# A change to a kernel

A Trainium2 kernel in Tile for eight cores. Each change is traced through the code before it is run; then its result is given, and at the end why.

## The inputs

From the reference program:

~~~python
D_MODEL = 2048
BATCH = 1
SEQ = 256
DEPTH = 1
CHUNK = 64
N_META = 16
D_MIX = D_MODEL
D_POOL = D_MIX // 2
POOL_WINDOWS = (2, 4, 8, 16)
N_POOL_GROUPS = len(POOL_WINDOWS)
POOL_GROUP = D_POOL // N_POOL_GROUPS
D_ATT = D_MIX - D_POOL
HEAD_DIM = 128
N_HEADS = D_ATT // HEAD_DIM
D_IN = D_POOL + 3 * D_ATT + N_HEADS
D_FF = ((8 * D_MODEL // 3 + 255) // 256) * 256
Q_BLOCK = 128
EPS = 1e-6
kernel_name = "hymba_pool_fox_macaron_block"
_drawn_inputs = setup_float32
def setup_float32(seed: int = 0) -> dict:
    key = jax.random.key(0)
    ks = jax.random.split(key, 20)
    f32 = jnp.float32
    def nrm(k, shape, s):
        return jax.random.normal(k, shape, f32) * s
    def gain(k, shape):
        return 1.0 + 0.05 * jax.random.normal(k, shape, f32)
    return {
        "x": jax.random.normal(ks[0], (BATCH, SEQ, D_MODEL), f32),
        "meta_tokens": nrm(ks[1], (N_META, D_MODEL), 1.0),
        "ffn1_norm": gain(ks[2], (DEPTH, D_MODEL)),
        "ffn1_w_gate": nrm(ks[3], (DEPTH, D_MODEL, D_FF), D_MODEL ** -0.5),
        "ffn1_w_up": nrm(ks[4], (DEPTH, D_MODEL, D_FF), D_MODEL ** -0.5),
        "ffn1_w_down": nrm(ks[5], (DEPTH, D_FF, D_MODEL), D_FF ** -0.5),
        "mix_norm": gain(ks[6], (DEPTH, D_MODEL)),
        "w_in": nrm(ks[7], (DEPTH, D_MODEL, D_IN), D_MODEL ** -0.5),
        "b_forget": jax.random.uniform(ks[8], (DEPTH, N_HEADS), f32, minval=1.0, maxval=5.0),
        "q_norm": gain(ks[9], (DEPTH, HEAD_DIM)),
        "k_norm": gain(ks[10], (DEPTH, HEAD_DIM)),
        "pool_w": nrm(ks[11], (DEPTH, N_POOL_GROUPS, POOL_GROUP, POOL_GROUP), POOL_GROUP ** -0.5),
        "pool_scale": 1.0 + 0.1 * jax.random.normal(ks[12], (DEPTH, D_POOL), f32),
        "w_out": nrm(ks[13], (DEPTH, D_MIX, D_MODEL), D_MIX ** -0.5),
        "ffn2_norm": gain(ks[14], (DEPTH, D_MODEL)),
        "ffn2_w_gate": nrm(ks[15], (DEPTH, D_MODEL, D_FF), D_MODEL ** -0.5),
        "ffn2_w_up": nrm(ks[16], (DEPTH, D_MODEL, D_FF), D_MODEL ** -0.5),
        "ffn2_w_down": nrm(ks[17], (DEPTH, D_FF, D_MODEL), D_FF ** -0.5),
    }
def setup_float32(seed=0):
    import zlib
    import numpy as np
    out = dict(_drawn_inputs(seed))
    spreads = {}
    factors = {'q_norm': 6.121, 'k_norm': 6.045, 'ffn2_norm': 3.357}
    for name, (base, spread) in spreads.items():
        noise = np.random.default_rng([zlib.crc32(name.encode()), seed]).standard_normal(out[name].shape)
        drawn = base * np.exp(spread * noise) if base else spread * noise
        out[name] = __import__('jax').numpy.asarray(drawn.astype(out[name].dtype))
    for name, factor in factors.items():
        out[name] = (out[name] * factor).astype(out[name].dtype)
    return out
def setup_inputs():
    return {k: jnp.asarray(v).astype(jnp.bfloat16) for k, v in setup_float32(0).items()}
~~~

## The kernel

This version passes the check below. Parts that the changes do not touch are left out, as marked.

~~~python
import ml_dtypes
import numpy as np
import concourse.bass as bass
import concourse.tile as tile
from concourse import masks, mybir
BF = mybir.dt.bfloat16
F32 = mybir.dt.float32
AF = mybir.ActivationFunctionType
OP = mybir.AluOpType
ET = mybir.EngineType
CORES = ("core_a", "core_b", "hbm")
GROUPS = [list(range(8))]
D = 2048
T = 272
NM = 16
S = 256
FF = 704
EPS = 1e-6
BIG = 1e30
KT = 16
HO = (0, 144)
HW = (144, 128)
LN_EXP = "natural_log_exp_and_others"
SILU = "silu_and_others"
def input_shard_spec():
    return {
# ... lines 27 to 32 left out
        "w_out": (None, None, CORES),
    }
def _tables():
    bf = ml_dtypes.bfloat16
    q = np.arange(128)[:, None]
    k = np.arange(T)[None, :]
    mask = np.zeros((128, 144 + T), np.float32)
# ... lines 40 to 46 stand in the diff
            t = j + NM
            full[core, t - w + 1 : t + 1, j] += 1.0 / w
            full[core, t, j] -= 1.0
# ... lines 50 to 55 stand in the diff
    band[:, 0:16, 2] = full[:, 128:144, 128:256]
    band[:, :, 3] = full[:, 144:272, 128:256]
    return mask.astype(bf), band.astype(bf), sel
def kernel(tc, ins, outs):
    nc = tc.nc
    with tc.manual_schedule(engines={ET.PE, ET.Activation, ET.DVE, ET.SP}):
        _body(tc, nc, ins, outs[0])
def _body(tc, nc, ins, out):
    pe, dve, act, pool, sp = nc.tensor, nc.vector, nc.scalar, nc.gpsimd, nc.sync
    pid = sp.partition_id()
    mask, band, sel = _tables()
    d_mask = nc.inline_tensor(mask, name="mask_tab")
    d_band = nc.inline_tensor(band, name="band_tab")
    d_sel = nc.inline_tensor(sel, name="sel_tab")
    SYNC = mybir.DependencyInfo(mybir.DependencyClass.Sync, mybir.DependencyReason.DATA)
    last = []
    def wload(o, i, after=None, depth=3, q=None):
        x = (q or sp).dma_start(out=o, in_=i)
        if depth and len(last) >= depth:
            tc.add_manual_dep(x.ins, last[-depth].ins.name, SYNC, reason="pace")
        if after is not None:
            tc.add_manual_dep(x.ins, after.ins.name, SYNC, reason="turn")
        last.append(x)
    def sload(o, i):
        sp.dma_start(out=o, in_=i)
    with (
        tc.sbuf_pool(name="sb", bufs=1) as sb,
        tc.sbuf_pool(name="wk", bufs=2) as wk,
        tc.psum_pool(name="ps", bufs=6) as ps,
        tc.psum_pool(name="pt", bufs=2) as pt,
    ):
        xrow = sb.tile([128, 2, D], BF, name="xrow", tag="late")
        xmeta = sb.tile([16, D], BF, name="xmeta", tag="lateh")
        nrm = sb.tile([16, 128], BF, name="nrm")
        xv = ins["x"][0].rearrange("(b p) d -> p b d", p=128)
        def load_x(c, q=None):
            cs = slice(c * 512, c * 512 + 512)
            wload(xrow[:, :, cs], xv[:, :, cs], depth=0, q=q)
        load_x(0, act)
# ... lines 95 to 102 stand in the diff
        ones = sb.tile([128, 128], BF, name="ones")
        dve.memset(ones[:], 1.0)
        onesf = sb.tile([128, 128], F32, name="onesf")
# ... lines 106 to 112 stand in the diff
        sq1 = sb.tile([128, 9], BF, name="sq1")
        dve.memset(sq1[:], 0.0)
        dve.memset(sq1[:, 8:9], 1.0)
        gu = {}
        def gu_tiles(n):
            gu[n] = [sb.tile([128, 4, 2 * FF], BF, name=f"{n}_gu{c}", tag=f"wgu{c}") for c in range(4)]
            g = ins[n + "_w_gate"][0].rearrange("(k p) f -> p k f", p=128)
            u = ins[n + "_w_up"][0].rearrange("(k p) f -> p k f", p=128)
            return g, u
        g1_, u1_ = gu_tiles("ffn1")
        def load_gu(n, gv, uv, c, grp, depth):
            t = gu[n][c]
            kd = slice(c * 4, c * 4 + 4)
            if grp == 0:
                wload(t[:, :, 320:FF], gv[:, kd, 320:FF], depth=depth)
                wload(t[:, :, FF + 320 :], uv[:, kd, 320:FF], depth=depth)
            else:
                wload(t[:, :, FF : FF + 320], uv[:, kd, 0:320], depth=depth)
                wload(t[:, :, 0:320], gv[:, kd, 0:320], depth=depth)
        load_x(1)
        load_gu("ffn1", g1_, u1_, 0, 0, 0)
# ... lines 134 to 145 left out
        for c in range(2, 4):
            load_gu("ffn1", g1_, u1_, c, 1, 0)
        rows = sb.tile([16, 128], BF, name="rows")
        dve.memset(rows[:], 0.0)
        sload(rows[0:2, :], ins["mix_norm"][0, bass.ds(pid * 256, 256)].rearrange("(m p) -> m p", p=128))
        sload(rows[2:4, :], ins["ffn2_norm"][0, bass.ds(pid * 256, 256)].rearrange("(m p) -> m p", p=128))
        sload(rows[4:5, :], ins["q_norm"][:, :])
        sload(rows[5:6, :], ins["k_norm"][:, :])
        sload(rows[8:16, :], ins["pool_scale"][0].rearrange("(k p) -> k p", p=128))
        wd1 = sb.tile([128, 5, D], BF, name="wd1", tag="wd1")
        wd1h = sb.tile([64, D], BF, name="wd1h", tag="wd1h")
        wd1v = ins["ffn1_w_down"][0]
        wload(wd1h[:], wd1v[640:704])
        for j in (3, 4, 0, 1, 2):
            wload(wd1[:, j], wd1v[j * 128 : j * 128 + 128])
# ... lines 161 to 165 left out
        def load_dn(n, tiles):
            w = ins[n + "_w_down"][0].rearrange("(r f) c -> f r c", r=8)
            for j in range(5):
                wload(tiles[0][:, j], w[j * 128 : j * 128 + 128])
# ... lines 170 to 176 stand in the diff
        bandt = sb.tile([128, 4, 128], BF, name="bandt")
        sload(bandt[:], d_band[bass.ds(pid, 1), :, :, :].rearrange("o p b t -> p (o b) t"))
# ... lines 179 to 185 stand in the diff
        pe.transpose(p0[:], nrm[:], ident[0:16, 0:16])
        dve.tensor_copy(gT[:], p0[:])
        xT = sb.tile([128, KT, T], BF, name="xT", tag="xT")
        p0 = pt.tile([128, KT, 16], BF, name="pmeta", tag="t")
        for k in range(KT):
            pe.transpose(p0[:, k, :], xmeta[:, k * 128 : k * 128 + 128], ident[0:16, 0:16])
# ... lines 192 to 197 stand in the diff
                pe.transpose(p[:, 128:256], xrow[:, 1, ks], ident)
                warmup(fill)
                if k % 2 == 0:
                    dve.tensor_scalar(xT[:, k, 16:], p[:], gT[:, k : k + 1], None, op0=OP.mult)
                else:
                    act.activation(xT[:, k, 16:], p[:], AF.Copy, scale=gT[:, k : k + 1])
# ... lines 204 to 207 left out
        colA = [gcol(3), gcol(4), ucol(2), ucol(3), ucol(4)]
        accA = []
        def mm_chunk(c, ks=range(4)):
            for k in (c * 4 + i for i in ks):
# ... lines 212 to 239 stand in the diff
            dg = wk.tile([128, 128], F32, name="dg", tag=("z", "rr", "sc")[idx], bufs=1)
            dve.tensor_scalar(dg[0:n_, 0:n_], ident[0:n_, 0:n_], ssq[0:n_, idx : idx + 1], None, op0=OP.mult)
            pe.matmul(prb[:, col : col + n_], onesf[0:n_, :], dg[0:n_, 0:n_], start=True, stop=True)
        dve.tensor_copy(rb1[:], prb[:])
        mm_chunk(3, range(1, 4))
        lo, hi = slice(0, 64), slice(64, 128)
        def proj(n, col, rhs, W, ks=range(KT), p=None):
            if p is None:
                p = ps.tile([128, W], F32, name="pgu", tag="acc")
            for k in ks:
                pe.matmul(p[:], gu[n][k // 4][:, k % 4, col : col + 128], rhs(k), start=k == ks_first, stop=k == ks_last)
            return p
        ks_first, ks_last = 0, KT - 1
        def sw(cc, dst, src, sem):
# ... lines 254 to 260 stand in the diff
            o = side * 4352 + (m * 1152 if h == 0 else 2304 + m * 1024)
            return hidr[:, o : o + 8 * HW[h]].rearrange("p (r t) -> p r t", r=8)
        hgA = sb.tile([128, 2, 8, 144], BF, name="hgA")
        hgB = sb.tile([128, 2, 8, 128], BF, name="hgB")
        hgh = (hgA, hgB)
        stA = sb.tile([72, 144], F32, name="stA")
        stB = sb.tile([72, 128], F32, name="stB")
        sth = (stA, stB)
        class Glu:
            def __init__(self, cc, rb, W, off, sems, nm):
                self.cc, self.rb, self.W, self.off, self.sems, self.nm = cc, rb, W, off, sems, nm
# ... lines 272 to 274 left out
            def _u(self, i):
                if i not in self.u:
                    self.u[i] = wk.tile([128, self.W], BF, name=f"u{self.nm}", tag="u", bufs=7)
                return self.u[i]
            def gate(self, i, p):
                self.g[i] = wk.tile([128, self.W], BF, name=f"g{self.nm}", tag="g", bufs=4)
                dve.tensor_tensor(self.g[i][:], p[:], self.rb[:], op=OP.mult)
            def up(self, i, p):
                dve.tensor_tensor(self._u(i)[hi], p[lo], self.rb[lo], op=OP.mult)
                dve.tensor_tensor(self._u(i + 1)[lo], p[hi], self.rb[hi], op=OP.mult)
            def mixed(self, p):
                self.g[5] = wk.tile([128, self.W], BF, name=f"gh{self.nm}", tag="gh", bufs=2)
                dve.tensor_tensor(self.g[5][lo], p[lo], self.rb[lo], op=OP.mult)
                dve.tensor_tensor(self._u(0)[lo], p[hi], self.rb[hi], op=OP.mult)
            def make(self, i, o):
                n_ = 128 if i < 5 else 64
                s1 = wk.tile([128, self.W], BF, name="s1", tag="s1")
                act.activation(s1[0:n_], self.g[i][0:n_], AF.Silu)
                dve.tensor_tensor(o[0:n_], s1[0:n_], self.u[i][0:n_], op=OP.mult)
            def send(self, i):
                n_ = 128 if i < 5 else 64
                hm = wk.tile([128, self.W], BF, name="hm", tag="hm", bufs=3)
                self.make(i, hm)
# ... lines 298 to 304 stand in the diff
        gc = sb.tile([128, 16], F32, name="gc")
        gqk = sb.tile([128, 1], F32, name="gqk")
        bcol = sb.tile([128, 1], F32, name="bcol")
        wi = sb.tile([128, 4, KT, 128], BF, name="wi", tag="late")
        wid = ins["w_in"][0].rearrange("(k p) f -> p k f", p=128)
        hm1 = sb.tile([128, 6, T], BF, name="hm1")
        with tc.collective(replica_groups=GROUPS, shared_outs=[hidr[:], hidh[:], hgA[:], hgB[:], stA[:], stB[:]], sems=12) as cc:
            sems = cc.sems
            x1 = lambda k: xT[:, k, :]
            G = Glu(cc, rb1, T, 0, None, "1")
# ... lines 315 to 321 left out
            G.mixed(proj("ffn1", gcol(-1), x1, T))
            G.make(5, hm1[:, 5, :])
            G.up(0, proj("ffn1", ucol(0), x1, T))
            G.gate(0, proj("ffn1", gcol(0), x1, T))
            G.make(0, hm1[:, 0, :])
            for m in range(2):
                ms = slice(m * 128, m * 128 + 128)
                p = pt.tile([128, T], BF, name="ptx", tag="t")
                pe.transpose(p[:, 0:16], xslm[:, ms], ident[0:16, 0:16])
                pe.transpose(p[:, 16:144], xsl[:, 0, ms], ident)
                pe.transpose(p[:, 144:272], xsl[:, 1, ms], ident)
                act.copy(h0T[:, m, :], p[:])
            G.up(1, proj("ffn1", ucol(1), x1, T))
            G.gate(1, proj("ffn1", gcol(1), x1, T))
            G.make(1, hm1[:, 1, :])
# ... lines 337 to 342 stand in the diff
                    wload(wi[:, c, k8], wid[:, k8, bass.ds(pid * 128 + col, 128)])
# ... lines 344 to 354 stand in the diff
                banks = [ps.tile([128, nb, W], F32, name=f"pd{h}{m}", tag="acc") for _ in range(0, 8, nb)]
                snd = xchg(0, h, m)
                full = (3, 4, 0, 1, 2)
                def one(d, j):
                    o = banks[d // nb][:, d % nb, :]
                    col = slice(d * 256 + m * 128, d * 256 + m * 128 + 128)
                    final = d % nb == nb - 1 or d == 7
                    if j < 5:
                        pe.matmul(o, wd1[:, j, col], hm1[:, j, cs], start=False, stop=final and j == full[-1])
                    else:
                        pe.matmul(o, wd1h[:, col], hm1[0:64, 5, cs], start=d % nb == 0, stop=False)
                def evac(b):
                    lo_, hi_ = b * nb, min(8, b * nb + nb)
                    src = banks[b][:, 0 : hi_ - lo_, :]
                    if b == 1:
                        act.copy(snd[:, lo_:hi_], src)
                    else:
                        dve.tensor_copy(snd[:, lo_:hi_], src)
                for d in range(8):
                    one(d, 5)
                if (h, m) == (0, 0):
                    for part in (full[0:4], full[4:]):
                        for d in range(8):
                            for j in part:
                                one(d, j)
                    for b in range(len(banks)):
                        evac(b)
                else:
                    for b in range(len(banks)):
                        for d in range(b * nb, min(8, b * nb + nb)):
# ... lines 385 to 390 stand in the diff
                cc.wait_inc(sem, inc, acquire=[dst])
            def sum1(h, m):
                p = pt.tile([128, HW[h]], F32, name="psum1", tag="t")
                rcv = xchg(1, h, m)
                for r in range(8):
                    pe.matmul(p[:], ident, rcv[:, r, :], start=r == 0, stop=r == 7)
# ... lines 397 to 406 stand in the diff
                for m in range(2):
                    pe.matmul(p[:], wf[:, m, :], hgs[:, m, cs], start=m == 0, stop=False)
                for m in range(2):
                    pe.matmul(p[:], sq1[:], sqs[:, m, cs], start=False, stop=m == 1)
                sts = wk.tile([9, HW[h]], F32, name="sts", tag="sts")
                act.copy(sts[:], p[:])
                inc = cc.remote_dma_broadcast_einops(sth[h][:], sts[:], remote_sem=sems[8 + 3 * h], repeat="R p f -> S (R p) f")
                cc.wait_inc(sems[8 + 3 * h], inc, acquire=[sth[h][:]])
                return cc.last_trigger
            down1(0, 0)
            down1(0, 1)
# ... lines 418 to 435 stand in the diff
            cum = sb.tile([128, T], F32, name="cum")
            vp = sb.tile([128, 3, 2, 128], BF, name="vp")
            ex = sb.tile([128, 64, 128], BF, name="ex", tag="wd1")
# ... lines 439 to 454 stand in the diff
                rb = sb.tile([128, W], F32, name=f"rb2{h}")
                act.activation(rb[:], p[:, 0, :], AF.Ln, scale=1.0 / D, bias=epst[:, 0:1])
                act.activation(rb[:], rb[:], AF.Exp, scale=-0.5)
                rb2[h] = rb
                fl = wk.tile([128, W], F32, name="fl", tag="fl", bufs=1)
                dve.tensor_tensor(fl[:], p[:, 1, :], rb[:], op=OP.mult)
                return fl
            def forget(h, fl):
                W = HW[h]
                cs = slice(HO[h], HO[h] + W)
                fa = wk.tile([128, W], F32, name="fa", tag="fa", bufs=1)
                act.activation(fa[:], fl[:], AF.Abs, bias=bcol[:, 0:1])
                act.activation(fa[:], fa[:], AF.Exp, scale=-1.0)
# ... lines 468 to 473 stand in the diff
                nk = 144 if h == 0 else T
                mk = maskt[:, 0:144] if h == 0 else maskt[:, 144:]
                bias = sb.tile([128, nk], F32, name=f"bias{h}")
# ... lines 477 to 500 stand in the diff
                t = wk.tile([128, 2, W], BF, name="vpT", tag="vpT")
                dve.tensor_tensor(t[:], zz[h, 1][:], rb2[h][:].unsqueeze(1).to_broadcast([128, 2, W]), op=OP.mult)
                return t
            def vp2(h, t):
                p = pt.tile([128, 4, 128], BF, name="pvt", tag="t")
                for c in range(2):
                    pe.transpose(p[:, c, :], t[:, c, 0:128], ident)
                    if h == 0:
                        pe.transpose(p[0:16, 2 + c, :], t[:, c, 128:144], ident)
                act.copy(vp[:, 2 * h], p[:, 0:2])
                if h == 0:
                    act.copy(vp[0:16, 1], p[0:16, 2:4])
            def pooled(h):
                p = pt.tile([128, 128], F32, name="ppool", tag="t")
                if h == 0:
                    pe.matmul(p[:], vp[:, 0, 1, :], bandt[:, 0], start=True, stop=False)
                    pe.matmul(p[:], vp[0:16, 1, 1, :], bandt[0:16, 1], start=False, stop=True)
                else:
                    pe.matmul(p[:], vp[0:16, 1, 1, :], bandt[0:16, 2], start=True, stop=False)
                    pe.matmul(p[:], vp[:, 2, 1, :], bandt[:, 3], start=False, stop=True)
                po = wk.tile([128, 128], BF, name="pooled", tag="pooled")
                act.copy(po[:], p[:])
                sw(cc2, mixr[:, h, 0], po[:], s2[h])
            def score(h, qn, bias):
# ... lines 525 to 530 left out
                pr = wk.tile([128, T], F32, name="pr", tag="pr", bufs=1)
                sm = wk.tile([128, 1], F32, name="sm", tag="sm")
                act.activation(pr[:, 0:nk], sc[:, 0:nk], AF.Exp, bias=mx[:, 0:1], scale=-1.0, accum_out=sm[:, 0:1])
                dve.reciprocal(sm[:], sm[:])
                pb_ = wk.tile([128, T], BF, name="prb", tag="prb")
                dve.tensor_scalar(pb_[:, 0:nk], pr[:, 0:nk], sm[:, 0:1], None, op0=OP.mult)
                return pb_
            def probT(h, pb_):
                p = pt.tile([128, 3, 128], BF, name="ppt", tag="t")
                t = wk.tile([128, 3, 128], BF, name="prT", tag="prT")
                pe.transpose(p[:, 0, :], pb_[:, 0:128], ident)
                if h == 1:
                    pe.transpose(p[:, 1, :], pb_[:, 144:272], ident)
                pe.transpose(p[0:16, 2, :], pb_[:, 128:144], ident)
                dve.tensor_copy(t[:, 0 : 1 + h], p[:, 0 : 1 + h])
                act.copy(t[0:16, 2], p[0:16, 2])
                return t
            def attend(h, t):
                p = pt.tile([128, 128], F32, name="po", tag="t")
                pe.matmul(p[:], vp[:, 0, 0, :], t[:, 0], start=True, stop=False)
                if h == 1:
                    pe.matmul(p[:], vp[:, 2, 0, :], t[:, 1], start=False, stop=False)
                pe.matmul(p[:], vp[0:16, 1, 0, :], t[0:16, 2], start=False, stop=True)
# ... lines 554 to 618 stand in the diff
                for m in range(2):
                    pe.matmul(p[:], ones[:, 0:1], sq2[:, m, cs], start=m == 0, stop=m == 1)
                sts = wk.tile([1, 128], F32, name="sts2", tag="sts2")
                act.copy(sts[:], p[:])
                inc = cc2.remote_dma_broadcast_einops(st2[:, h], sts[:], remote_sem=s2[6 + 3 * h], repeat="R p f -> S (R p) f")
                cc2.wait_inc(s2[6 + 3 * h], inc, acquire=[st2[:, h]])
            def rstd3(h):
                rb = sb.tile([128, 128], F32, name=f"rb3{h}")
                p = pt.tile([128, 128], F32, name="prs2", tag="t")
                pe.matmul(p[:], onesf[0:8, :], st2[:, h], start=True, stop=True)
# ... lines 629 to 640 stand in the diff
            load_dn("ffn2", wd2)
            wout(0, 0, 1)
# ... lines 643 to 653 stand in the diff
            fin2(1, 1)
            stat2(1)
        fin = sb.tile([128, 2, 8, 256], BF, name="fin", tag="xT")
        with tc.collective(replica_groups=GROUPS, shared_outs=[hidr[:], hidh[:], fin[:]], sems=14) as cc3:
            s3 = cc3.sems
            rstd3(0)
            identf = sb.tile([128, 128], F32, name="identf")
            dve.tensor_copy(identf[:], ident)
            h2n = sb.tile([128, 2, 256], F32, name="h2n")
            def resid(h):
                p = pt.tile([128, 256], F32, name="ph2", tag="t")
                for m in range(2):
                    pe.transpose(p[:, m * 128 : m * 128 + 128], h2T[:, m, h * 128 : h * 128 + 128], identf[:])
                act.copy(h2n[:, h, :], p[:])
            order = list(range(0, KT, 2)) + list(range(1, KT, 2))
            ks_first, ks_last = order[0], order[-1]
            GL = {}
            for h in range(2):
                xs = lambda k: h2g[:, h, k % 2, k // 2, :]
                cols = (("u", 2), ("g", 3), ("u", 3), ("g", 4), ("u", 4))
                acc = [ps.tile([128, 128], F32, name="pgu", tag="acc") for _ in cols]
                for part in (order[0:8], order[8:16]):
                    for p, (kind, i) in zip(acc, cols):
# ... lines 677 to 711 left out
~~~

## The check

Each version is built for the chip and then run in the instruction-level simulator with its race detector on. The run must end, and the outputs must be finite and agree with the reference within bounds. A version can fail by a data race, a semaphore race, a deadlock, NaN or inf, wrong values, a read of memory that it has not written, or a refusal by the build. The simulator fills memory that was never written with NaN and refuses most reads of bytes that still belong to an earlier tile. Tile gives a tile its slot at its first write; tiles of one tag take their slots in the order in which the code first writes them, while other ready work may be reordered; a deadlock over slots is found when the kernel is built. The race detector takes semaphore waits and drains, with what follows from them, as order. Queue order serves between TensorE's matmuls and transposes, except in the row-tile case below; on another engine it does not order a compute instruction's write after an earlier compute instruction's read, whatever the distance. It also counts as data races, when nothing orders them, two engines on one PSUM bank and 32-partition quadrant, reads included; two matmuls from different row tiles of one tiling mode into one bank and quadrant; and two Pool instructions in which different Q7 cores both read or both write the same 16 partitions, the cores being counted from each operand's start partition. A wait on an engine's compute instruction covers its earlier compute instructions. Most reads of SBUF or PSUM bytes last written under another tensor's name are refused, padding included.

## Change 1, to the kernel above

~~~diff
--- before.py
+++ after.py
@@ -40,7 +40,7 @@
     mask[:, 0:144] = np.where(k <= NM + q, 0.0, BIG)[:, 0:144]
     mask[:, 144:] = np.where(k <= 144 + q, 0.0, BIG)
     full = np.zeros((8, T, S), np.float32)
-    sel = np.zeros((8, 72, 256), np.float32)
+    sel = np.zeros((8, 72, 384), np.float32)
     for core in range(8):
         w = (2, 4, 8, 16)[core // 2]
         for j in range(S):
@@ -50,6 +50,7 @@
         for r in range(8):
             sel[core, r * 9 + 8, 0:128] = 1.0
             sel[core, r * 9 + core, 128:256] = 1.0
+            sel[core, r * 9 + 8, 256:384] = 128.0 * EPS / D
     band = np.zeros((8, 128, 4, 128), np.float32)
     band[:, :, 0] = full[:, 0:128, 0:128]
     band[:, 0:16, 1] = full[:, 128:144, 0:128]
@@ -95,8 +96,9 @@
         wload(xmeta[:], ins["meta_tokens"][:, :], depth=0, q=act)
         wload(nrm[:], ins["ffn1_norm"][0].rearrange("(k p) -> k p", p=128), depth=0, q=act)
         act.preload_act_table_set(LN_EXP)
-        warm = sb.tile([128, 512], BF, name="warm", tag="warm")
-        dve.memset(warm[:], 0.0)
+        hidr = sb.tile([128, 40 * S], BF, name="hidr")
+        warm = hidr[:, 0:512]
+        dve.memset(warm, 0.0)
         ident = sb.tile([128, 128], BF, name="ident")
         masks.make_identity(nc, ident[:])
         ident = ident[:]
@@ -106,7 +108,9 @@
         dve.memset(onesf[:], 1.0)
         epst = sb.tile([128, 1], F32, name="epst")
         dve.memset(epst[:], EPS)
-        ssq = sb.tile([128, 6], F32, name="ssq")
+        eps2 = sb.tile([128, 1], F32, name="eps2")
+        dve.memset(eps2[:], EPS * EPS)
+        ssq = sb.tile([128, 11], F32, name="ssq")
         dve.memset(ssq[:], 0.0)
         wf = sb.tile([128, 2, 9], BF, name="wf")
         dve.memset(wf[:], 0.0)
@@ -170,7 +174,7 @@
             wload(tiles[1][:], w[640:704])
         bfr = sb.tile([1, 1], BF, name="bfr")
         sload(bfr[:], ins["b_forget"][:, bass.ds(pid, 1)])
-        selt = sb.tile([72, 256], F32, name="selt")
+        selt = sb.tile([72, 384], F32, name="selt")
         sload(selt[:], d_sel[bass.ds(pid, 1), :, :].rearrange("o p t -> p (o t)"))
         maskt = sb.tile([128, 144 + T], BF, name="maskt")
         sload(maskt[:], d_mask[:, :])
@@ -179,7 +183,7 @@
         def warmup(n):
             for _ in range(n):
                 p = ps.tile([128, 512], F32, name="pwarm", tag="acc")
-                pe.matmul(p[:], warm[:, 0:128], warm[:], start=True, stop=True)
+                pe.matmul(p[:], warm[:, 0:128], warm, start=True, stop=True)
         warmup(6)
         gT = sb.tile([128, 16], F32, name="gT")
         p0 = pt.tile([128, 16], BF, name="p0", tag="t")
@@ -192,6 +196,9 @@
         dve.tensor_tensor(xT[:, :, 0:16], p0[:], gT[:].unsqueeze(2).to_broadcast([128, KT, 16]), op=OP.mult)
         def trans_chunk(c, fill=0):
             for k in range(c * 4, c * 4 + 4):
+                trans(k, fill)
+        def trans(k, fill=0):
+            if True:
                 ks = slice(k * 128, k * 128 + 128)
                 p = pt.tile([128, S], BF, name="ptx", tag="t")
                 pe.transpose(p[:, 0:128], xrow[:, 0, ks], ident)
@@ -212,28 +219,27 @@
                 for i, col in enumerate(colA):
                     pe.matmul(accA[i][:], gu["ffn1"][c][:, k - c * 4, col : col + 128], xT[:, k, :], start=k == 0, stop=k == KT - 1)
         junk = sb.tile([128, D], BF, name="junk", tag="wo")
-        def xsq(half):
-            cs = slice(half * 1024, half * 1024 + 1024)
-            for b in range(2):
-                act.activation(junk[:, cs], xrow[:, b, cs], AF.Square, accum_out=ssq[:, 2 * b + half + 1 : 2 * b + half + 2])
+        def xsq(b, q):
+            cs = slice(q * 512, q * 512 + 512)
+            i = 3 + b * 4 + q
+            act.activation(junk[:, cs], xrow[:, b, cs], AF.Square, accum_out=ssq[:, i : i + 1])
         trans_chunk(0, 1)
         trans_chunk(1, 1)
         accA += [ps.tile([128, T], F32, name=f"accA{i}", tag="acc") for i in range(5)]
         junk2 = sb.tile([16, D], BF, name="junk2", tag="pw")
-        dve.scalar_tensor_tensor(junk2[:], xmeta[:], 1.0, xmeta[:], op0=OP.mult, op1=OP.mult, accum_out=ssq[0:16, 0:1])
-        xsq(0)
-        mm_chunk(0)
-        trans_chunk(2)
-        trans_chunk(3)
-        mm_chunk(1)
-        xsq(1)
-        dve.tensor_tensor(ssq[:, 1:2], ssq[:, 1:2], ssq[:, 2:3], op=OP.add)
-        dve.tensor_tensor(ssq[:, 2:3], ssq[:, 3:4], ssq[:, 4:5], op=OP.add)
+        for k in range(8):
+            mm_chunk(k // 4, (k % 4,))
+            trans(k + 8)
+            if k % 2:
+                xsq(0, k // 2)
+                xsq(1, k // 2)
+            if k == 1:
+                dve.scalar_tensor_tensor(junk2[:], xmeta[:], 1.0, xmeta[:], op0=OP.mult, op1=OP.mult, accum_out=ssq[0:16, 0:1])
+        dve.tensor_reduce(ssq[:, 1:3], ssq[:, 3:11].rearrange("p (b q) -> p b q", q=4), axis=mybir.AxisListType.X, op=OP.add)
         mm_chunk(2)
         act.activation(ssq[:, 0:3], ssq[:, 0:3], AF.Ln, scale=1.0 / D, bias=epst[:, 0:1])
         act.activation(ssq[:, 0:3], ssq[:, 0:3], AF.Exp, scale=-0.5)
         act.preload_act_table_set(SILU)
-        mm_chunk(3, range(0, 1))
         rb1 = sb.tile([128, T], F32, name="rb1")
         prb = pt.tile([128, T], F32, name="prb", tag="t")
         for col, n_, idx in ((0, 16, 0), (16, 128, 1), (144, 128, 2)):
@@ -254,7 +260,6 @@
             inc = cc.remote_dma_broadcast_einops(dst, src, remote_sem=sem, repeat="R p f -> S p R f")
             cc.wait_inc(sem, inc, acquire=[dst])
             return cc.last_trigger
-        hidr = sb.tile([128, 40 * S], BF, name="hidr")
         hid = hidr[:].rearrange("p (j r t) -> p j r t", j=5, r=8)
         hidh = sb.tile([64, 8, S], BF, name="hidh")
         def xchg(side, h, m):
@@ -298,7 +303,8 @@
                 cs = slice(self.off, self.off + self.W)
                 dst = hid[:, i, :, cs] if i < 5 else hidh[:, :, cs]
                 self.trig = sw(self.cc, dst, hm[0:n_], self.sems[i])
-        h0T = sb.tile([128, 2, T], F32, name="h0T")
+        h0T = sb.tile([128, 2, T], BF, name="h0T")
+        hgain = sb.tile([128, 2, T], F32, name="hgain")
         h1T = sb.tile([128, 2, T], F32, name="h1T")
         hgs = sb.tile([128, 2, T], BF, name="hgs")
         sqs = sb.tile([128, 2, T], BF, name="sqs")
@@ -337,6 +343,12 @@
             G.gate(2, proj("ffn1", gcol(2), x1, T))
             G.make(2, hm1[:, 2, :])
             act.preload_act_table_set(LN_EXP)
+            pw = sb.tile([128, 4, 2, 256], BF, name="pw", tag="pw")
+            wload(pw[:], ins["pool_w"][0].rearrange("g (m p) c -> p g m c", p=128))
+            wo = sb.tile([128, KT, 256], BF, name="wo", tag="wo")
+            wov = ins["w_out"][0].rearrange("(k p) c -> p k c", p=128)
+            for c in range(2):
+                wload(wo[:, c * 8 : c * 8 + 8], wov[:, c * 8 : c * 8 + 8])
             for c, col in enumerate((1024, 2048, 3072, 0)):
                 for kk in range(2):
                     k8 = slice(kk * 8, kk * 8 + 8)
@@ -344,11 +356,15 @@
             p = pt.tile([128, 16], BF, name="pgc", tag="t")
             pe.transpose(p[:], rows[:], ident[0:16, 0:16])
             dve.tensor_copy(gc[:], p[:])
+            ghalf = sb.tile([128, 2], F32, name="ghalf")
+            dve.tensor_scalar(ghalf[:], gc[:, 0:2], 0.5, None, op0=OP.mult)
+            for m in range(2):
+                dve.tensor_scalar(hgain[:, m, :], h0T[:, m, :], gc[:, m : m + 1], None, op0=OP.mult)
             dve.scalar_tensor_tensor(gqk[:], gc[:, 4:5], -float(1.0 / np.sqrt(np.float32(128.0))), gc[:, 5:6], op0=OP.mult, op1=OP.mult)
             p = pt.tile([128, 1], F32, name="pb", tag="t")
             pe.matmul(p[:], ones[0:1, :], bfr[0:1, 0:1], start=True, stop=True)
             dve.tensor_copy(bcol[:], p[:])
-            def down1(h, m):
+            def down1(h, m, mid=None):
                 W = HW[h]
                 cs = slice(HO[h], HO[h] + W)
                 nb = 3 if h == 0 else 4
@@ -385,6 +401,8 @@
                             for j in full:
                                 one(d, j)
                         evac(b)
+                        if b == 0 and mid is not None:
+                            mid()
                 sem = sems[2 * h + m]
                 dst = xchg(1, h, m)
                 inc = cc.remote_dma_broadcast_einops(dst, snd, remote_sem=sem, rearrange="R p S w -> S p R w")
@@ -397,10 +415,11 @@
                 return fin1(h, m, p)
             def fin1(h, m, p):
                 cs = slice(HO[h], HO[h] + HW[h])
+                dve.scalar_tensor_tensor(hgs[:, m, cs], p[:], ghalf[:, m : m + 1], hgain[:, m, cs], op0=OP.mult, op1=OP.add)
+                sw(cc, hgh[h][:, m], hgs[:, m, cs], sems[6 + 3 * h + m])
                 dve.scalar_tensor_tensor(h1T[:, m, cs], p[:], 0.5, h0T[:, m, cs], op0=OP.mult, op1=OP.add)
-                dve.tensor_scalar(hgs[:, m, cs], h1T[:, m, cs], gc[:, m : m + 1], None, op0=OP.mult)
                 act.activation(sqs[:, m, cs], h1T[:, m, cs], AF.Square)
-                return sw(cc, hgh[h][:, m], hgs[:, m, cs], sems[6 + 3 * h + m])
+                dve.tensor_scalar(hgain[:, m, cs], h1T[:, m, cs], gc[:, 2 + m : 3 + m], None, op0=OP.mult)
             def stat1(h):
                 cs = slice(HO[h], HO[h] + HW[h])
                 p = pt.tile([9, HW[h]], F32, name="pst", tag="t")
@@ -418,18 +437,20 @@
             sum1(0, 0)
             down1(1, 0)
             sum1(0, 1)
-            tA = stat1(0)
-            down1(1, 1)
-            sum1(1, 0)
-            pw = sb.tile([128, 4, 2, 256], BF, name="pw", tag="pw")
-            wload(pw[:], ins["pool_w"][0].rearrange("g (m p) c -> p g m c", p=128))
-            wo = sb.tile([128, KT, 256], BF, name="wo", tag="wo")
-            wov = ins["w_out"][0].rearrange("(k p) c -> p k c", p=128)
-            for c in range(2):
-                wload(wo[:, c * 8 : c * 8 + 8], wov[:, c * 8 : c * 8 + 8])
+            down1(1, 1, lambda: stat1(0))
             g2_, u2_ = gu_tiles("ffn2")
-            def load_gu2(c, grp):
-                load_gu("ffn2", g2_, u2_, c, grp, 3)
+            def load_gu2(grp, depth):
+                for c in range(4):
+                    t = gu["ffn2"][c]
+                    for h in range(2):
+                        k2 = slice(h * 2, h * 2 + 2)
+                        kd = slice(c * 4 + h * 2, c * 4 + h * 2 + 2)
+                        if grp == 0:
+                            wload(t[:, k2, 320:FF], g2_[:, kd, 320:FF], depth=depth)
+                            wload(t[:, k2, FF + 320 :], u2_[:, kd, 320:FF], depth=depth)
+                        else:
+                            wload(t[:, k2, FF : FF + 320], u2_[:, kd, 0:320], depth=depth)
+                            wload(t[:, k2, 0:320], g2_[:, kd, 0:320], depth=depth)
             zz = {}
             rb2 = {}
             kn = sb.tile([128, T], F32, name="kn")
@@ -439,16 +460,20 @@
             mixr = ex[:, 0:32].rearrange("p (h c r) f -> p h c r f", h=2, c=2)
             h2g = ex[:, 32:64].rearrange("p (h m r) f -> p h m r f", h=2, m=2)
             st2 = sb.tile([8, 2, 128], F32, name="st2")
-            def win(h, c, ks=range(KT)):
-                if c % 2 == 0 and ks[0] == 0:
-                    zz[h, c // 2] = ps.tile([128, 2, HW[h]], F32, name=f"pz{h}{c}", tag="acc")
-                p = zz[h, c // 2]
-                for i in ks:
-                    m, r = i // 8, i % 8
-                    pe.matmul(p[:, c % 2, :], wi[:, c, 2 * r + m, :], hgh[h][:, m, r, :], start=i == 0, stop=i == KT - 1)
+            def win(h, m, cs):
+                if not zz:
+                    pass
+                for c in cs:
+                    if (h, c // 2) not in zz:
+                        zz[h, c // 2] = ps.tile([128, 2, HW[h]], F32, name=f"pz{h}{c}", tag="acc")
+                    p = zz[h, c // 2]
+                    for r in range(8):
+                        pe.matmul(
+                            p[:, c % 2, :], wi[:, c, 2 * r + m, :], hgh[h][:, m, r, :],
+                            start=m == 0 and c % 2 == 0 and r == 0, stop=m == 1 and c % 2 == 1 and r == 7,
+                        )
             def stats(h):
                 W = HW[h]
-                cs = slice(HO[h], HO[h] + W)
                 p = pt.tile([128, 2, W], F32, name="psel", tag="t")
                 pe.matmul(p[:, 0, :], selt[:, 0:128], sth[h][:], start=True, stop=True)
                 pe.matmul(p[:, 1, :], selt[:, 128:256], sth[h][:], start=True, stop=True)
@@ -468,6 +493,10 @@
                 act.activation(fa[:], fa[:], AF.Ln, bias=1.0)
                 mn = wk.tile([128, W], F32, name="mn", tag="mn", bufs=1)
                 dve.tensor_scalar(mn[:], fl[:], bcol[:, 0:1], 0.0, op0=OP.add, op1=OP.min)
+                return mn, fa
+            def forget2(h, mn, fa):
+                W = HW[h]
+                cs = slice(HO[h], HO[h] + W)
                 dve.tensor_tensor(mn[:], mn[:], fa[:], op=OP.subtract)
                 init = 0.0 if h == 0 else cum[:, 143:144]
                 dve.tensor_tensor_scan(cum[:, cs], onesf[:, 0:1].to_broadcast([128, W]), mn[:], init, op0=OP.mult, op1=OP.add)
@@ -477,24 +506,22 @@
                 dve.tensor_tensor(bias[:], cum[:, 0:nk], mk, op=OP.add)
                 return bias
             def norm1(h):
-                W = HW[h]
-                z = wk.tile([128, 2, W], F32, name="z", tag="z", bufs=1)
-                dve.tensor_tensor(z[:], zz[h, 0][:], rb2[h][:].unsqueeze(1).to_broadcast([128, 2, W]), op=OP.mult)
-                zs = wk.tile([128, 2, W], BF, name="zs", tag="zs")
-                act.activation(zs[:], z[:], AF.Square)
-                return z, zs
-            def norm2(h, z, zs):
+                zs = wk.tile([128, 2, HW[h]], BF, name="zs", tag="zs")
+                act.activation(zs[:], zz[h, 0][:], AF.Square)
+                return zs
+            def norm2(h, zs):
                 W = HW[h]
                 p = pt.tile([128, 2, W], F32, name="pn", tag="t")
-                pe.matmul(p[:], ones[:], zs[:], start=True, stop=True)
+                pe.matmul(p[:], selt[:, 256:384], sth[h][:].unsqueeze(1).to_broadcast([72, 2, W]), start=True, stop=False)
+                pe.matmul(p[:], ones[:], zs[:], start=False, stop=True)
                 rr = wk.tile([128, 2, W], F32, name="rr", tag="rr", bufs=1)
-                act.activation(rr[:], p[:], AF.Ln, scale=1.0 / 128, bias=epst[:, 0:1])
+                act.activation(rr[:], p[:], AF.Ln, scale=1.0 / 128, bias=eps2[:, 0:1])
                 act.activation(rr[:], rr[:], AF.Exp, scale=-0.5)
                 cs = slice(HO[h], HO[h] + W)
                 q0 = W - 128
                 qn = sb.tile([128, 128], F32, name=f"qn{h}")
-                dve.scalar_tensor_tensor(qn[:], z[:, 0, q0:], gqk[:, 0:1], rr[:, 0, q0:], op0=OP.mult, op1=OP.mult)
-                dve.tensor_tensor(kn[:, cs], z[:, 1, :], rr[:, 1, :], op=OP.mult)
+                dve.scalar_tensor_tensor(qn[:], zz[h, 0][:, 0, q0:], gqk[:, 0:1], rr[:, 0, q0:], op0=OP.mult, op1=OP.mult)
+                dve.tensor_tensor(kn[:, cs], zz[h, 0][:, 1, :], rr[:, 1, :], op=OP.mult)
                 return qn
             def vp1(h):
                 W = HW[h]
@@ -554,65 +581,76 @@
                 at = wk.tile([128, 128], BF, name="att", tag="att")
                 dve.tensor_copy(at[:], p[:])
                 return sw(cc2, mixr[:, h, 1], at[:], s2[2 + h])
-            win(0, 0)
-            win(0, 1)
+            win(0, 0, range(4))
+            sum1(1, 0)
+            win(0, 1, (0, 1))
             sum1(1, 1)
-            stat1(1)
-            for c in range(4):
-                load_gu2(c, 0)
+            load_gu2(0, 2)
         with tc.collective(replica_groups=GROUPS, shared_outs=[ex[:], st2[:]], sems=10) as cc2:
             s2 = cc2.sems
+            zsA = norm1(0)
             flA = stats(0)
-            zA = norm1(0)
-            win(0, 2)
-            qA = norm2(0, *zA)
-            win(0, 3)
-            biasA = forget(0, flA)
+            win(0, 1, (2, 3))
+            mfA = forget(0, flA)
+            qA = norm2(0, zsA)
+            biasA = forget2(0, *mfA)
             tvA = vp1(0)
-            win(1, 0)
+            win(1, 0, range(4))
             prA = score(0, qA, biasA)
             vp2(0, tvA)
-            win(1, 1)
+            win(1, 1, (0, 1))
+            zsB = norm1(1)
+            pooled(0)
             flB = stats(1)
-            zB = norm1(1)
-            pooled(0)
-            win(1, 2)
             tA_ = probT(0, prA)
-            qB = norm2(1, *zB)
-            win(1, 3, range(0, 8))
+            win(1, 1, (2, 3))
+            mfB = forget(1, flB)
             tatA = attend(0, tA_)
-            win(1, 3, range(8, 16))
+            qB = norm2(1, zsB)
+            biasB = forget2(1, *mfB)
+            tvB = vp1(1)
+            load_gu2(1, 2)
             wd2 = dn_tiles("ffn2", "late")
-            for c in range(4):
-                load_gu2(c, 1)
-            biasB = forget(1, flB)
-            tvB = vp1(1)
+            pwT = sb.tile([128, 4, 2, 256], BF, name="pwT", tag="xT")
+            def fold1():
+                for b in range(2):
+                    p = pt.tile([128, 2, 2, 256], BF, name="ppw", tag="t")
+                    for g in range(2):
+                        for dd in range(2):
+                            for m in range(2):
+                                pe.transpose(p[:, g, dd, m * 128 : m * 128 + 128], pw[:, 2 * b + g, m, dd * 128 : dd * 128 + 128], ident)
+                    dve.tensor_tensor(
+                        pwT[:, 2 * b : 2 * b + 2].rearrange("p g d c -> p (g d) c"), p[:].rearrange("p g d c -> p (g d) c"),
+                        gc[:, 8 + 4 * b : 12 + 4 * b].unsqueeze(2).to_broadcast([128, 4, 256]), op=OP.mult,
+                    )
+            def fold2(g):
+                p = ps.tile([128, 2, 256], F32, name="pfold", tag="acc")
+                for m in range(2):
+                    for dd in range(2):
+                        pe.matmul(p[:, m, :], pwT[:, g, dd, m * 128 : m * 128 + 128], wo[:, 2 * g + dd, :], start=dd == 0, stop=dd == 1)
+                if g % 2:
+                    act.copy(wo[:, 2 * g : 2 * g + 2, :], p[:])
+                else:
+                    dve.tensor_copy(wo[:, 2 * g : 2 * g + 2, :], p[:])
             h2T = sb.tile([128, 2, S], F32, name="h2T")
             h2s = sb.tile([128, 2, S], BF, name="h2s")
             sq2 = sb.tile([128, 2, S], BF, name="sq2")
-            mixo = sb.tile([128, 2, 8, 128], BF, name="mixo")
             ph = {}
             rb3 = {}
-            def mixmm(h, g):
-                p = ps.tile([128, 2, 128], F32, name="pmx", tag="acc")
-                for dd in range(2):
-                    for m in range(2):
-                        pe.matmul(p[:, dd, :], pw[:, g, m, dd * 128 : dd * 128 + 128], mixr[:, h, 0, 2 * g + m, :], start=m == 0, stop=m == 1)
-                act.activation(mixo[:, h, 2 * g, :], p[:, 0, :], AF.Copy, scale=gc[:, 8 + 2 * g : 9 + 2 * g])
-                dve.tensor_scalar(mixo[:, h, 2 * g + 1, :], p[:, 1, :], gc[:, 9 + 2 * g : 10 + 2 * g], None, op0=OP.mult)
             def wout(h, m, part):
                 if part == 0:
                     ph[h, m] = ps.tile([128, 128], F32, name=f"ph{h}{m}", tag="acc")
                 p = ph[h, m]
                 for k in range(8):
-                    src = mixo[:, h, k, :] if part == 0 else mixr[:, h, 1, k, :]
+                    src = mixr[:, h, part, k, :]
                     pe.matmul(p[:], wo[:, part * 8 + k, m * 128 : m * 128 + 128], src, start=part == 0 and k == 0, stop=part == 1 and k == 7)
             def fin2(h, m):
                 cs = slice(h * 128, h * 128 + 128)
-                dve.tensor_tensor(h2T[:, m, cs], ph[h, m][:], h1T[:, m, NM + h * 128 : NM + h * 128 + 128], op=OP.add)
-                dve.tensor_scalar(h2s[:, m, cs], h2T[:, m, cs], gc[:, 2 + m : 3 + m], None, op0=OP.mult)
+                c1 = slice(NM + h * 128, NM + h * 128 + 128)
+                dve.scalar_tensor_tensor(h2s[:, m, cs], ph[h, m][:], gc[:, 2 + m : 3 + m], hgain[:, m, c1], op0=OP.mult, op1=OP.add)
+                sw(cc2, h2g[:, h, m], h2s[:, m, cs], s2[4 + 3 * h + m])
+                dve.tensor_tensor(h2T[:, m, cs], ph[h, m][:], h1T[:, m, c1], op=OP.add)
                 act.activation(sq2[:, m, cs], h2T[:, m, cs], AF.Square)
-                sw(cc2, h2g[:, h, m], h2s[:, m, cs], s2[4 + 3 * h + m])
             def stat2(h):
                 cs = slice(h * 128, h * 128 + 128)
                 p = pt.tile([1, 128], F32, name="pst2", tag="t")
@@ -629,12 +667,13 @@
                 act.activation(rb[:], p[:], AF.Ln, scale=1.0 / D, bias=epst[:, 0:1])
                 act.activation(rb[:], rb[:], AF.Exp, scale=-0.5)
                 rb3[h] = rb
+            fold1()
             prB = score(1, qB, biasB)
             vp2(1, tvB)
             for g in range(4):
-                mixmm(0, g)
+                fold2(g)
+            tB_ = probT(1, prB)
             pooled(1)
-            tB_ = probT(1, prB)
             wout(0, 0, 0)
             wout(0, 1, 0)
             tatB = attend(1, tB_)
@@ -643,11 +682,9 @@
             fin2(0, 0)
             wout(0, 1, 1)
             fin2(0, 1)
-            for g in range(4):
-                mixmm(1, g)
-            stat2(0)
             wout(1, 0, 0)
             wout(1, 1, 0)
+            stat2(0)
             wout(1, 0, 1)
             fin2(1, 0)
             wout(1, 1, 1)
~~~

### Trace

1. Hunks in order.
- `sel`/`selt`: 256 to 384 columns, with 128·EPS/D in rows r·9+8.
- `hidr` is allocated early, and `warm` becomes its columns 0:512.
- `eps2` is new; `ssq` goes to 11 columns.
- `warmup` takes the slice; `trans` is split out.
- The front loop over `mm_chunk`, `trans` and `xsq` is rebuilt, and `mm_chunk(3, range(0, 1))` is removed.
- `h0T` becomes BF; `hgain` and `ghalf` are new.
- The `pw` and `wo` loads move earlier (tags pw, wo).
- `down1` gains `mid`; `fin1` is reordered.
- `stat1(0)` moves into `mid`, and the `load_gu2` loads are split.
- `win` is rewritten with one start per bank.
- `forget` is split; `norm1`/`norm2` use raw `zz`.
- The schedule is rewritten; `stat1(1)` is removed, and `mixmm`/`mixo` give way to `fold1`/`fold2` and `pwT` (tag xT).
- `fin2` is reordered.

2. `warm = hidr[:, 0:512]`. Can a peer write these columns while PE reads them? `xchg(1, h, m)` starts at 4352, so remote exchange data lands at 4352 and above. Columns 0:512 are the side 0 send area, written locally by `evac` under the same tensor name, which Tile orders after the warmup reads. The memset precedes `warmup(6)`. No conflict.

3. `ssq` columns. For b=0,q=0 the index is 3; for b=0,q=3 it is 6; for b=1,q=3 it is 10. `rearrange("p (b q)", q=4)` over 3:11 gives [128,2,4], reduced to columns 1 and 2. The loop calls `xsq(…, k // 2)` at k=1,3,5,7, so q=0..3 are all covered. Column 0 is written at k=1. Sums are correct.

4. Which k reach `accA`? The loop gives `mm_chunk(k // 4, (k % 4,))`: first k=0, middle k=4 (chunk 1, element 0), last k=7. `trans(k + 8)` fills xT 8..15 and the earlier `trans_chunk(0, 1)`, `trans_chunk(1, 1)` fill 0..7. `mm_chunk(2)` covers 8..11. The removed line covered 12. The surviving line after `rb1` is `mm_chunk(3, range(1, 4))`, i.e. 13, 14, 15. The hunk's 28 old lines end inside the `for col` loop, so that line is unchanged. k=12 is therefore never accumulated for the five `colA` blocks (gates 3 and 4, ups 2 to 4). One sixteenth of their contraction is missing: finite but wrong values, seen only when outputs are compared.

5. `hgain`. It is written from `h0T` and `gc[:, m]` after `gc` is copied. `fin1` gives p·(gain/2) + h0·gain, equal to the old (0.5p + h0)·gain. `h0T` in BF holds transposed bf16 values exactly. Afterwards `hgain` is overwritten by h1·`gc[:, 2+m]`, and Tile tracks the earlier read. `fin2` then gives (ph + h1)·gain. Correct.

6. `pw`/`wo` moved ahead of `wi`. Their tags last held `junk2` and `junk`, used only in the front section. Nothing later needs either. Slots are free.

7. `win` flags. `pz` is [128,2,144] fp32, 1152 bytes, one bank. The start occurs at m=0, c even, r=0 and clears the bank's bits. The first c=1 matmul (r=0) then finds clear bits and overwrites, as the Trainium skill's PSUM page describes for first_mm on only the first matmul in a bank. The later c=1 matmuls and m=1 add. Stop is at m=1, c odd, r=7. For h=0, c=0..3 get m=0, then (0,1) and (2,3) get m=1; h=1 likewise. Sound.

8. `norm2` algebra. Old: z·(mean z² + eps)^-½ with z = zz·rb. New: p/128 = mean zz² + eps·ss/D, plus eps² as bias, which equals mean zz² + eps/rb². Identical. The moving operand [72,2,W] repeats `sth[h]`, a legal source repeat; the output is at most 288 columns, one bank. It reads `sth[h]`, so each half must have its writer.

9. Who writes `sth`? `stA` and `stB` receive data only in `stat1`: `cc.remote_dma_broadcast_einops(sth[h][:], sts[:], remote_sem=sems[8 + 3 * h], …)`, followed by `cc.wait_inc(..., acquire=[sth[h][:]])`. New calls: `down1(1, 1, lambda: stat1(0))`. In `down1(1, 1)` the else branch runs, and at b=0 `mid()` calls `stat1(0)` once. That is h=0: `stA`, sem 8.

10. Where is `stat1(1)`? The old line after `sum1(1, 1)` is deleted; in its place stands only `load_gu2(0, 2)`. Could `sum1` or `fin1` call it? `sum1` returns `fin1(h, m, p)`, and `fin1` does two `scalar_tensor_tensor`, one `sw`, one Square and one `tensor_scalar`; no `stat1`. Could the second collective? Its printed calls are `norm1`, `stats`, `win`, `forget` and the rest, and `stat1` uses `cc`, not `cc2`. No call remains, so `stB` gets no bytes and sem 11 no increment.

11. Who reads `stB`? `flB = stats(1)` issues `pe.matmul(p[:, 0, :], selt[:, 0:128], sth[h][:], …)` with h=1, and `norm2(1, zsB)` reads it again. No wait on sem 11 exists, so nothing hangs. PE reads [72,128] fp32 never written, on every schedule.

12. Fold. `ppw` is [128,2,2,256] BF, 2048 bytes, one bank. `pwT[:, g, dd, m·128…]` has dd on partitions, scale column 8+2g+dd, and `fold2` sums dd into rows m: the pool weight times `w_out`. wo slots 2g, 2g+1 match ranks k=2g+m in `mixr[:, h, 0]`. `pwT` fits in the xT slot, whose readers ended. Acc slots: four `zz` are released by `norm2` and `vp1`, all issued before `fold2(0)`. The lines of `score` are left out.

13. `load_gu2` covers, in k pairs, the same four column ranges that `load_gu` did; both groups are called. Space: `mixo` (4096 bytes) and `warm` (1024) go; `hgain` (2176) and 512 bytes of `selt` come; `h0T` halves. Net smaller.

14. Weighing. Two certain faults: k=12 missing (wrong values at the comparison) and `stB` read without a writer. The second is met first, when `stats(1)` runs in the middle of the kernel. A build refusal of a never-written tile, or NaN reported as such, remains possible, though `stB[:]` is declared in `shared_outs`. The forecast is a read of memory never written.

Verdict before the run: it reads memory that it has not written, or goes out of bounds (chance of passing: 2 in 100).

### Result

The version read memory that it had not written, or went out of bounds.

~~~text
concourse.bass_interp.WorkerFailure: Worker process crashed during simulation: 1 (exit code 1), 2 (exit code 1), 3 (exit code 1), 4 (exit code 1), 5 (exit code 1), 7 (exit code 1)
Worker 1 raised RuntimeError: Attempt to read data for sbuf tensor stB_416 (id: 43) accessed memory that's uninitialized
(The other workers' errors are in this exception's `raised`, and on stderr.)
~~~

## Trying a fix

Steps 10 and 11 found it: `stB_416` is `stB`, which worker 1 reads through `sth[1]` because the change dropped `stat1(1)`. The call belongs after `sum1(1, 1)`, inside `cc`. Step 4 names a second dropped contribution, k=12, which `mm_chunk(3)` supplies.

~~~diff
--- before.py
+++ after.py
@@ -248,5 +248,5 @@
             pe.matmul(prb[:, col : col + n_], onesf[0:n_, :], dg[0:n_, 0:n_], start=True, stop=True)
         dve.tensor_copy(rb1[:], prb[:])
-        mm_chunk(3, range(1, 4))
+        mm_chunk(3)
         lo, hi = slice(0, 64), slice(64, 128)
         def proj(n, col, rhs, W, ks=range(KT), p=None):
@@ -586,4 +586,5 @@
             win(0, 1, (0, 1))
             sum1(1, 1)
+            stat1(1)
             load_gu2(0, 2)
         with tc.collective(replica_groups=GROUPS, shared_outs=[ex[:], st2[:]], sems=10) as cc2:
~~~

Both columns of `sqs` and `hgs` for h=1 are complete after `sum1(1, 1)`, so `stat1(1)` fills `stB` on all cores and announces semaphore 11 of 12, used nowhere else. `mm_chunk(3)` gives each `accA` bank all sixteen k, with `stop` still at k=15. No tile is added; one `pt` slot is briefly used. The remaining risk is a fault hidden in the rewritten second half, around the fold and left-out `score` lines. Chance of passing: 85 in 100.

The patched version passed the check.

The run confirms that the two edits together pass; neither was tested alone, and the patched version was not run on a chip. Both restore missing work, so the patch cures. `mm_chunk(3)` keeps the change's removal of the early k=12 matmuls and places them, in the code, after the `rb1` copy. "No tile is added" is false: `stat1(1)` also makes `pst` and `sts` tiles, in existing tags. The forecast's risk in `score` guessed at left-out lines.

## Why change 1 failed

The deciding rule comes from the check: a matmul's read of an operand needs bytes already written. In this kernel a wait is announced only in the helper that also makes its send, here `stat1`, so deleting the call leaves neither data nor an unmet count. Before the change, `stat1(1)` stood after `sum1(1, 1)`, and its `acquire=[sth[h][:]]` made this core's later reads wait for all senders.

A chip would be harmed too (not run). By the code, no core ever sends the second half's statistics, so `rb2[1]`, the forget logits and the q/k normalisation would be computed from leftover SBUF bytes.

The trace in hindsight. Steps 10 and 11 decided it, and both hold. Step 14 ranked the two faults correctly, and its doubt about a build refusal is settled: the program was built and simulated.

Step 4's second fault is real by the code. The first run stopped before any comparison, so its effect alone was not run. The patched version does not have it, since `mm_chunk(3)` covers k=12 to 15.

Step 12 left the lines of `score` unchecked and said so.

To carry over. When a reschedule moves or splits per-half calls that fill a shared receive buffer, list for each half the one call that sends into it, and check that this call still stands before the first reader. When its `wait_inc` disappears with it, no hang points to the loss.
